# A change to a kernel

A Trainium2 kernel in raw Bass. Each change is traced through the code before it is run; then its result is given, and at the end why.

## The inputs

From the reference program:

~~~python
D_MODEL = 1024
BATCH = 1
SEQ = 512
DEPTH = 1
MIX_DIM = D_MODEL
RWKV_HEADS = 8
RWKV_HEAD_DIM = 64
RWKV_DIM = RWKV_HEADS * RWKV_HEAD_DIM
LORA_W = 64
LORA_A = 64
LORA_G = 128
DIFF_HEADS = 4
DIFF_HEAD_DIM = 64
DIFF_DIM = DIFF_HEADS * 2 * DIFF_HEAD_DIM
RWKV_COLS = 3 * RWKV_DIM + LORA_W + LORA_A + LORA_G
DIFF_COLS = 3 * DIFF_DIM
IN_COLS = RWKV_COLS + DIFF_COLS
Q_BLOCK = 128
D_FF = 2816
CONV_WIDTH = 3
DECAY_SCALE = math.exp(-0.5)
RWKV_LN_EPS = 64e-5
NORM_EPS = 1e-6
SUBLN_EPS = 1e-5
NEG_INF = -1e30
D_CONV = D_MODEL // 2
D_POOL = D_MODEL // 2
D_SC = D_MODEL // 2
CONV_A_K = 31
SC_K = 3
POOL_WINDOWS = (2, 4, 8, 16)
N_POOL_GROUPS = len(POOL_WINDOWS)
POOL_GROUP_DIM = D_POOL // N_POOL_GROUPS
POOL_OUT_DIM = D_MODEL // N_POOL_GROUPS
MAX_WINDOW = max(POOL_WINDOWS)
N_BRANCH = 3
PROJ_SPLITS = (D_CONV, 2 * D_CONV, 2 * D_CONV + D_POOL, 2 * D_CONV + D_POOL + D_SC,
               2 * D_CONV + D_POOL + 2 * D_SC, 2 * D_CONV + D_POOL + 3 * D_SC)
def setup_inputs(seed=0):
    out = dict(first_inputs(seed))
    for name, value in second_inputs(seed + 1).items():
        if name != "x":
            out[name + "_2"] = value
    return out
def setup_inputs(seed=0):
    import zlib
    import numpy as np
    out = dict(_drawn_inputs(seed))
    spreads = {}
    factors = {'k_k': 6.963,
     'ln_x_b': 4.177,
     'lambda_q1': 5.401,
     'conv_b': 2.723,
     'norm_mix_g_2': 3.634,
     'conv_a_b_2': 21.926,
     'ln_a_g_2': 34.076,
     'ln_a_b_2': 30.727,
     'pool_scale_2': 7.391,
     'norm_x_g_2': 8.0,
     'norm_mem_g_2': 8.0,
     'norm_ffn_g_2': 4.288,
     'b_rg_2': 29.867,
     'b_re_2': 49.485,
     'norm_f_g_2': 7.901}
    for name, (base, spread) in spreads.items():
        noise = np.random.default_rng([zlib.crc32(name.encode()), seed]).standard_normal(out[name].shape)
        drawn = base * np.exp(spread * noise) if base else spread * noise
        out[name] = __import__('jax').numpy.asarray(drawn.astype(out[name].dtype))
    for name, factor in factors.items():
        out[name] = (out[name] * factor).astype(out[name].dtype)
    return out
~~~

## The kernel

This version passes the check below. Parts that the changes do not touch are left out, as marked.

~~~python
import math
from contextlib import ExitStack
import concourse.bass as bass
from concourse import mybir
F32 = mybir.dt.float32
F32R = mybir.dt.float32r
ALU = mybir.AluOpType
ACT = mybir.ActivationFunctionType
AX = mybir.AxisListType
P = 128
D = 1024
S = 512
# ... lines 13 to 48 left out
CCOLS = [("ident", P), ("ones", P), ("blk", P), ("eps", 8), ("alibi", S), ("mask_nr", 2 * HD), ("mask_lv", LEVELS * HD),
         ("reset", S), ("spare", S), ("id64", HD), ("invcnt", 4 * POOL_PAD), ("rank", 4),
# ... lines 51 to 67 left out
def build(nc, xT, memT, wstream, params, consts, lora, poolw, normf, out):
    with ExitStack() as ctx:
# ... lines 70 to 160 left out
        YD = [nc.dram_tensor(f"YD{h}", (4, 4, P, S), F32, kind="Internal").ap() for h in range(2)]
# ... lines 162 to 173 left out
        most = at("most", [2], ar + 57 * KB + 384)
# ... lines 175 to 207 left out
        def cs(name, a=0, b=None):
            o, w = CO[name]
            return cst[:, o + a:o + (w if b is None else b)]
        def pr(name, a, b=None):
            o, _ = PO[name]
            return par[:, o + a:o + (a + 1 if b is None else b)]
        ident, ones, blk = cs("ident"), cs("ones"), cs("blk")
        loaded = [sem(f"loaded{i}") for i in range(RING)]
        in_x, in_xb, in_mem = sem("in_x"), sem("in_xb"), sem("in_mem")
        in_par, in_rest = sem("in_par"), sem("in_rest")
        hi_done, split_done = sem("hi_done"), sem("split_done")
        acc_ready, evac, ev_used = sem("acc_ready"), sem("evac"), sem("ev_used")
        sq_ready, sq_used = sem("sq_ready"), sem("sq_used")
        st_sum, sd_ready, rs_ready, rb_ready = sem("st_sum"), sem("sd_ready"), sem("rs_ready"), sem("rb_ready")
        xn_ready, x_ready = sem("xn_ready"), sem("x_ready")
        dchain, achain = sem("dchain"), sem("achain")
        names = ("lam_dot lora_act at_sc at_mx at_e at_p at_t at_te at_o at_sq at_ss at_sd at_done rk_up rk_upg "
                 "rk_sig rk_g rk_kk rk_cum rk_ksq rk_kss rk_kmx rk_ksd rk_exp rk_hat rk_bsum rk_bonus rk_tok "
                 "rk_toke rk_nr rk_ak rk_q rk_qm rk_t rk_tm rk_tt rk_tte rk_x rk_xe rk_wu rk_wue rk_z rk_zs rk_gh "
                 "rk_gs rk_hs rk_s rk_st rk_y rk_ys rk_y1 rk_mu rk_d rk_dsq rk_var op_n op_hi la_rr la_sp rk_sd "
                 "rk_vr rk_vs rk_kr rk_ks at_rr at_sp rk_done mixed gelu_done hid_ready acc_added ch_ready la_in "
                 "la_mu la_d la_sq la_sum la_var la_sd la_y la_act ac_ready p_mm mg_ready mem_ready xs_sc xs_mx "
                 "xs_e xs_p xs_t xs_te xs_o xs_hi xs_done rt_lg rt_sub rt_exp final_ready stored fchain f_tok "
                 "f_toke f_mask f_count f_flag f_g f_idx f_tx f_xh f_xl f_silu f_hid f_ht f_hh f_hl f_y f_ye "
                 "xf_ready fs_ready y_out0 y_out1 in_row0 in_row1 in_row2 in_row3 rx_hi rx_lo rx_g f_w").split()
        s = {n: sem(n) for n in names}
        def in_beats(main, side, pairs=4):
            for ct in range(pairs):
                for beat in BEATS:
                    if beat in main:
                        main[beat](ct)
                    for name in SIDE.get(beat, ()):
                        if name in side:
                            side[name](ct + 1)
                        elif name[:-1] in side and name[-1].isdigit():
                            side[name[:-1]](TT * ct + int(name[-1]))
                        elif "head_" + name in side:
                            side["head_" + name](ct)
        def g_bank(k, banks):
            return 2 + k % 2 if banks == 2 else k % 4
        def merged(m):
            return (MGa if m < 4 else MGb)[:, m % 4, :]
        def x_bank(u):
            return (mb[:, 0, 0:N_MEM], mb[:, 1, 0:N_MEM], acc[:, 2, 0:N_MEM])[u % 3]
        def bank(hh, x):
            return (mb if hh else acc)[:, x if hh else 2 + x, :]
        def turn_bank(hh):
            return acc[:, 1 - hh, 0:TT * HD]
        def hp(c):
            return slice(HD * c, HD * c + HD)
        block = ctx.enter_context(nc.Block())
        @block.sync
        def _(sp):
            first = CO["alibi"][0]
            sp.dma_start(XT[:, 0:4, :], xT[:, 0:4, :]).then_inc(in_x, 16)
            sp.dma_start(XT[:, 4:8, :], xT[:, 4:8, :]).then_inc(in_xb, 16)
            sp.dma_start(cst[:, 0:first], consts[:, 0:first]).then_inc(in_par, 16)
            sp.dma_start(par[:, :], params).then_inc(in_par, 16)
            for n in range(RING):
                sp.dma_start(raw[:, n, :], wstream[n]).then_inc(loaded[n], 16)
            sp.dma_start(cst[:, first:], consts[:, first:]).then_inc(in_rest, 16)
            sp.dma_start(lor[:, :, :], lora).then_inc(in_rest, 16)
            sp.dma_start(pw[:, :, :], poolw).then_inc(in_rest, 16)
            def load(n, slot, used=None):
                sp.wait_ge(acc_ready, TILES_TO[n - RING] if used is None else used)
                src = wstream[n] if isinstance(n, int) else wstream[bass.ds(n, 1)].rearrange("a p n -> p (a n)")
                sp.dma_start(raw[:, slot, :], src).then_inc(loaded[slot], 16)
            def load_range(a, b):
                assert (b - a) % RING == 0
                tiles = TILES_TO[a] - TILES_TO[a - RING]
                assert all(TILES_TO[n] - TILES_TO[n - RING] == tiles for n in range(a, b - RING))
                with sp.Fori(0, (b - a) // RING) as i:
                    for j in range(RING):
# ... lines 281 to 286 stand in the diff
            load(14, 2)
            load(15, 3)
            sp.wait_ge(s["rk_done"], 4)
            sp.dma_start(XT[:, :, :], xT).then_inc(in_xb, 16)
            load_range(16, 64)
            for n in range(64, 78):
                load(n, n % RING)
            sp.wait_ge(s["p_mm"], KT)
            sp.dma_start(MT[:, :, :], memT).then_inc(in_mem, 16)
            sp.dma_start(NF[:, :], normf).then_inc(in_rest, 16)
            for n in range(78, 86):
                load(n, n % RING)
            load_range(86, 102)
            load(102, 2)
            for t in range(TT):
                sp.wait_ge(s["f_toke"], 2 * t + 2)
                sp.dma_start(XD[t * P:(t + 1) * P, :], HN[:, t, :]).then_inc(s["stored"], 16)
            load_range(103, 147)
            for t in range(TT):
                sp.wait_ge(s["final_ready"], t + 1)
                sp.dma_start(out[t * P:(t + 1) * P, :], XTK[:, t, :]).then_inc(s["stored"], 16)
            sp.wait_ge(s["stored"], 32 * TT)
        @block.gpsimd
        def _(pool):
            for n in POOL_LOW:
                slot = n % RING
                pool.wait_ge(hi_done, n + 1)
                if n:
                    pool.wait_ge(split_done, n)
                nc.gpsimd.tensor_tensor(wl[:, slot].rearrange("p a b c -> p (a b c)"), raw[:, slot, :],
                                        wh[:, slot].rearrange("p a b c -> p (a b c)").bitcast(F32),
                                        ALU.subtract).then_inc(split_done, 1)
            pool.wait_ge(s["stored"], 16 * TT)
            for g in range(4):
                for e in range(4):
                    pool.wait_ge(s["f_idx"], 4 * g + e + 1)
                    if g:
                        pool.wait_ge(s["f_tx"], 4 * (g - 1) + e + 1)
                    at_row = bass.IndirectOffsetOnAxis(rows_in[:, 4 * g + e:4 * g + e + 1], 0)
# ... lines 326 to 332 stand in the diff
                    for x in range(2):
                        at_row = bass.IndirectOffsetOnAxis(rows_out[:, x, t:t + 1], 0)
                        nc.gpsimd.indirect_dma_start(YG[x][:, t, :], None, YD[h].rearrange("g e p d -> (g e p) d"),
                                                     at_row).then_inc(s[f"in_row{t}"], 16)
        @block.tensor
        def _(pe):
            mm = nc.tensor.matmul
            def mm3(out_, a, b, start, stop):
                mm(out_, a[0], b[0], start=start, stop=False)
                mm(out_, a[0], b[1], start=False, stop=False)
                return mm(out_, a[1], b[0], start=False, stop=stop)
            def begin_block(n, t, tiles=2):
                pe.wait_ge(split_done, n + 1)
                for j in range(tiles):
                    if not isinstance(t, int) or t + j >= 4:
                        pe.wait_ge(evac, t + (j - 3))
            def block_tiles(n, t, slot, bank, xs=(XH, XL), kt=KT, ns=S, need=None):
                begin_block(n, t)
                for k in range(kt):
                    if need is not None:
                        pe.wait_ge(need[0], need[1] + k)
                    for j in range(2):
                        last = mm3(acc[:, (bank + j) % 4, 0:ns], (wh[:, slot, k, j, :], wl[:, slot, k, j, :]),
                                   (xs[0][:, k, 0:ns], xs[1][:, k, 0:ns]), k == 0, k == kt - 1)
                        if k == kt - 1:
                            last.then_inc(acc_ready, 1)
            def stage_blocks(name, count, need, xs=(XH, XL), ns=S, start=0):
                for b in range(start, start + count):
                    n, t = B0[name] + b, T0[name] + 2 * b
                    block_tiles(n, t, n % RING, t % 4, xs, ns=ns, need=need if b == start else None)
            def token_tiles(n, t, xs, lots):
                begin_block(n, t)
                for j, toks in enumerate(lots):
                    for c, tok in enumerate(toks):
                        for k in range(KT):
                            last = mm3(acc[:, (t + j) % 4, c * 256:(c + 1) * 256],
                                       (xs[0][:, k, tok * P:(tok + 1) * P], xs[1][:, k, tok * P:(tok + 1) * P]),
                                       (wh[:, n % RING, k].rearrange("p a b -> p (a b)"),
                                        wl[:, n % RING, k].rearrange("p a b -> p (a b)")), k == 0, k == KT - 1)
                    last.then_inc(acc_ready, 1)
            def norm_sums(r, nt=TT):
                pe.wait_ge(sq_used, KT * (r + 1))
                for t in range(nt):
                    last = mm(mb[:, 0, t:t + 1], sqa[:, t * P:(t + 1) * P], ones[:, 0:1], start=True, stop=True)
                last.then_inc(st_sum, 1)
            def norm_spread(r, nt=TT):
                pe.wait_ge(rs_ready, r + 1)
                for t in range(nt):
                    last = mm(mb[:, 1, t * P:(t + 1) * P], rs[:, t:t + 1].to_broadcast([P, P]), ident,
                              start=True, stop=True)
                last.then_inc(rb_ready, 1)
            def norm(r):
                if r in SUMMED:
                    pe.wait_ge(evac, {2: T0["ffn"], 4: T0["mix"]}[r])
                    for m in range(KT):
                        pe.wait_ge(sq_ready, KT * r + m + 1)
                        for t in range(TT):
                            last = mm(acc[:, t, 0:1], sq[:, m % 2, t * P:(t + 1) * P], ones[:, 0:1],
                                      start=(m == 0), stop=(m == KT - 1))
                        last.then_inc(sq_used, 1)
                else:
                    norm_sums(r)
                norm_spread(r)
            pe.wait_ge(in_par, 32)
            norm(0)
            stage_blocks("in", 11, (xn_ready, 1))
            for b in (11, 12):
                token_tiles(B0["in"] + b, T0["in"] + 2 * b, (XH, XL), ((0, 1), (2, 3)))
            def scores(u):
                h, i = divmod(u, TT)
                if u == 0:
                    pe.wait_ge(evac, 26)
# ... lines 405 to 429 left out
            def head_spread(h):
                pe.wait_ge(s["at_rr"], h + 1)
                for t in range(TT):
                    last = mm(mb[:, 2, t * P:(t + 1) * P], hn[:, t:t + 1].to_broadcast([P, P]), ident,
# ... lines 434 to 440 left out
            def pair_spread(dst, src):
                for t in range(TT):
                    for hh in range(2):
                        last = mm(dst[HD * hh:HD * hh + HD, t * P:(t + 1) * P],
                                  src[:, t, hh:hh + 1].to_broadcast([P, HD]), ident, start=True, stop=True)
                return last
            def up(ct):
                if ct == 0:
                    pe.wait_ge(evac, 26)
                    pe.wait_ge(in_rest, 48)
# ... lines 451 to 659 left out
            for b in range(4):
# ... lines 661 to 671 left out
                elif b == 2:
                    pe.wait_ge(s["la_rr"], 1)
                    for y in range(TT):
                        last = mm(mb[:, 1, y * P:(y + 1) * P], hn[:, y:y + 1].to_broadcast([P, P]), ident,
# ... lines 676 to 739 left out
            def spread_gate(i, e):
# ... lines 741 to 744 left out
                for t in range(TT):
                    last = mm(mb[:, 2 + e % 2, t * P:(t + 1) * P], gcur[:, t, e:e + 1].to_broadcast([P, P]), ident,
# ... lines 747 to 856 left out
        def _(act):
            actv = nc.scalar.activation
            chain_n = [0]
            def link(ins):
                chain_n[0] += 1
                ins.then_inc(achain, 1)
                act.wait_ge(achain, chain_n[0])
# ... lines 864 to 890 left out
            def norm_root(r, nt=TT, preload=True):
                if preload:
                    actv(sml[:, 60:61], cs("eps", 0, 1), ACT.Sqrt)
# ... lines 894 to 899 left out
                actv(sd[:, 0:nt], sums, ACT.Sqrt, bias=cs("eps", 0, 1), scale=1.0 / D).then_inc(sd_ready, 1)
# ... lines 901 to 953 left out
            def head_root(h):
                act.wait_ge(s["at_ss"], h + 1)
                actv(hn, mb[:, 2, 0:TT], ACT.Sqrt, bias=cs("eps", 1, 2), scale=1.0 / P).then_inc(s["at_sd"], 1)
# ... lines 957 to 1014 left out
            def var(ct):
                act.wait_ge(s["rk_var"], ct + 1)
                actv(vn, acc[:, 2, 0:2 * TT].rearrange("p (t h) -> p t h", h=2), ACT.Sqrt, bias=cs("eps", 2, 3),
# ... lines 1018 to 1089 left out
            for b in range(4):
# ... lines 1091 to 1101 left out
                elif b == 1:
                    actv(sml[:, 60:61], cs("eps", 0, 1), ACT.Sqrt)
                    act.wait_ge(s["la_var"], 1)
                    actv(hn, mb[:, 1, 0:TT], ACT.Sqrt, bias=cs("eps", 0, 1),
# ... lines 1106 to 1151 left out
                    actv(XRH[:, m, :], XT[:, m, :], ACT.Copy).then_inc(s["rx_hi"], 1)
                    square(56 + m, XT[:, m, :])
            def x_gained(b):
                for m in (2 * b, 2 * b + 1):
                    actv(XTG[:, m, :], XT[:, m, :], ACT.Copy, scale=pr("norm_ffn", m)).then_inc(s["rx_g"], 1)
            def x_turned(u):
                h, i = divmod(u, TT)
                act.wait_ge(s["xs_t"], u + 1)
                if i == 0 and h:
                    act.wait_ge(s["xs_o"], 2 * h)
                actv(PTx[:, :, i * P:(i + 1) * P], mb[:, 2 + u % 2, 0:2 * P].rearrange("p (a b) -> p a b", a=2),
                     ACT.Copy).then_inc(s["xs_te"], 1)
            x_exp(0)
            for u in range(4 * TT):
                if u + 1 < 4 * TT:
                    x_exp(u + 1)
                x_turned(u)
                if u % TT == TT - 1:
                    h = u // TT
                    for v in range(2):
                        act.wait_ge(s["xs_o"], 2 * h + v + 1)
                        actv(XH[:, 2 * h + v, :], acc[:, v, :], ACT.Copy).then_inc(s["xs_hi"], 1)
            for b in range(4):
                ahead(B0["xo"] + b)
                for m in (2 * b, 2 * b + 1):
                    take_s(T0["xo"] + m, E0["xo"] + m)
                if b:
                    x_parts(b - 1)
                    x_gained(b - 1)
            x_parts(3)
            actv(sml[:, 60:61], cs("eps", 0, 1), ACT.Sqrt)
            act.wait_ge(s["rt_lg"], 1)
            actv(LGT[:, :], mb[:, 2, :], ACT.Copy).then_inc(s["rt_exp"], 1)
            norm_root(7, preload=False)
            x_gained(3)
            actv(sml[:, 61:62], cs("eps", 0, 1), ACT.Exp)
            def slots_upper(i, e):
                act.wait_ge(s["f_tx"], i * 4 + (e + 1))
                for h in range(2):
                    actv(XH[:, 4 * h:4 * h + 4, e * P:(e + 1) * P], acc[:, 2 + h, :].rearrange("p (k c) -> p k c", k=4),
                         ACT.Copy).then_inc(s["f_xh"], 1)
            def gathered(i, last=False):
                n0, t0 = B0["moe"], T0["moe"]
                def next_block(b):
                    if last:
                        ahead(n0 + 36 + b)
                    else:
                        ahead(n0 + b, i)
                def hidden_upper(b):
                    act.wait_ge(s["f_ht"], i * 8 + (b + 1))
                    actv(GHH[:, b, :], mb[:, 2 + b % 2, 0:P], ACT.Copy).then_inc(s["f_hh"], 1)
                for b in range(8):
                    act.wait_ge(acc_ready, i * 24 + (t0 + 2 * b + 2))
                    actv(tmp[:, b % 2, 0:P], acc[:, b % 2, 0:P], ACT.Silu).then_inc(s["f_silu"], 1)
                    if b:
                        hidden_upper(b - 1)
                    next_block(b + 1)
                    if b % 2 and not last:
                        slots_upper(i + 1, b // 2)
                    elif b % 2:
                        if b == 1:
                            act.wait_ge(s["stored"], 16 * TT)
                        for h in range(2):
                            act.wait_ge(s["f_tok"], 8 + b + h)
                            actv(XTK[:, b // 2, 512 * h:512 * h + 512], acc[:, 2 + h, :],
                                 ACT.Copy).then_inc(s["f_toke"], 1)
                hidden_upper(7)
                if last:
                    actv(sml[:, 63:64], cs("eps", 0, 1), ACT.Sqrt)
                for b in range(4):
                    h, c = b // 2, slice(256 * (b % 2), 256 * (b % 2) + 256)
# ... lines 1223 to 1229 stand in the diff
                    act.wait_ge(acc_ready, i * 24 + (t0 + 16 + 2 * b + 2))
                    actv(YB[:, h, 2:4, c], mb[:, 2 * (b % 2) + 1, :].rearrange("p (e c) -> p e c", e=2),
                         ACT.Copy).then_inc(s["f_ye"], 1)
                    if b % 2:
                        act.wait_ge(s["f_ye"], i * 8 + (2 * b + 3))
                        dst = YD[h][i] if isinstance(i, int) else \
                            YD[h][bass.ds(i, 1)].rearrange("a e p d -> (a e) p d")
                        act.dma_start(dst.rearrange("e p d -> p e d"), YB[:, h]).then_inc(s[f"y_out{h}"], 16)
                    if b == 3:
                        next_block(12)
            for x in range(2):
                a, e = ((1, 2), (11, 12))[x]
                act.wait_ge(s["rt_sub"], 1 + x)
                actv(rt[:, e, :], rt[:, a, :], ACT.Exp).then_inc(s["rt_exp"], 1)
                for q in range(3 * x, 3 + 5 * x):
                    t, half = q // 2, q % 2
                    if q == 0:
                        act.wait_ge(rs_ready, 8)
                    act.wait_ge(s["f_tok"], q + 1)
                    actv(HN[:, t, 512 * half:512 * half + 512], mb[:, 2 + q % 2, :], ACT.Copy,
                         scale=rs[:, t:t + 1]).then_inc(s["f_toke"], 1)
            act.wait_ge(s["f_flag"], 1)
            crowded = act.value_load(flag[0:1, 0:1])
            def row_sums(first, per):
                for t in range(TT):
                    act.wait_ge(s["xf_ready"], first + per * (t + 1))
                    link(actv(sq[:, :, :].rearrange("p a b -> p (a b)"), XTK[:, t, :], ACT.Square,
                              accum_out=fss[:, t:t + 1]))
                    link(actv(fsd[:, t:t + 1], fss[:, t:t + 1], ACT.Sqrt, bias=cs("eps", 0, 1), scale=1.0 / D))
                    act.nop().then_inc(s["fs_ready"], 1)
            chained = chain_n[0]
            with act.If(crowded > 0):
                for k in range(KT):
                    operand_upper(7, k)
                with act.Fori(0, 3) as i:
                    group("moe", i, 8)
                group("moe", 3, 8)
                actv(sml[:, 63:64], cs("eps", 0, 1), ACT.Sqrt)
                for q in range(8):
                    t, half = q // 2, q % 2
                    act.wait_ge(s["f_tok"], q + 9)
                    actv(XTK[:, t, 512 * half:512 * half + 512], acc[:, 2 + q % 2, :],
                         ACT.Copy).then_inc(s["xf_ready"], 1)
                row_sums(0, 2)
            chain_n[0] = chained
# ... lines 1275 to 1282 stand in the diff
                with act.Fori(0, 3) as i:
                    gathered(i)
                gathered(3, last=True)
                row_sums(0, 1)
        @block.vector
        def _(dve):
            v = nc.vector
            state = {"sem": dchain, "base": 0, "n": 0}
            def link(ins):
                state["n"] += 1
                ins.then_inc(state["sem"], 1)
                dve.wait_ge(state["sem"], state["base"] + state["n"])
            def loop(count, per, body):
                b, n = state["base"], state["n"]
                with dve.Fori(0, count) as i:
                    state["base"], state["n"] = i * per + (b + n), 0
                    body(i)
                    assert state["n"] == per, state["n"]
                state["base"], state["n"] = b, n + count * per
            def add_squares(q, w=S):
                dve.wait_ge(sq_ready, q + 1)
                if q % KT == 0:
                    v.tensor_copy(sqa[:, 0:w], sq[:, q % 2, 0:w]).then_inc(sq_used, 1)
                else:
                    dve.wait_ge(sq_used, q)
                    v.tensor_tensor(sqa[:, 0:w], sqa[:, 0:w], sq[:, q % 2, 0:w], ALU.add).then_inc(sq_used, 1)
            def norm_recip(r, nt=TT):
                dve.wait_ge(sd_ready, r + 1)
                v.reciprocal(rs[:, 0:nt], sd[:, 0:nt]).then_inc(rs_ready, 1)
            def split(src, hi, lo, done):
                link(v.tensor_copy(hi, src))
                v.tensor_tensor(lo, src, hi.bitcast(F32), ALU.subtract).then_inc(done, 1)
            def operand(r, gname):
                dve.wait_ge(rb_ready, r + 1)
                if r:
                    dve.wait_ge(xn_ready, OPERANDS[r])
                for k in range(KT + 1):
                    if k < KT:
                        if k >= 2:
                            dve.wait_ge(xn_ready, OPERANDS[r] + k - 1)
                        v.scalar_tensor_tensor(out=tmp[:, k % 2, :], in0=XT[:, k, :], scalar=pr(gname, k),
                                               in1=mb[:, 1, :], op0=ALU.mult, op1=ALU.mult).then_inc(s["op_n"], 1)
                    if k:
                        dve.wait_ge(s["op_hi"], OPERANDS[r] + k)
                        v.tensor_tensor(XL[:, k - 1, :], tmp[:, (k - 1) % 2, :], XH[:, k - 1, :].bitcast(F32),
                                        ALU.subtract).then_inc(xn_ready, 1)
            def residual(r, gname):
                dve.wait_ge(rb_ready, r + 1)
                for m in range(KT):
                    link(v.scalar_tensor_tensor(out=tmp[:, m % 2, :], in0=Fo[:, m, :], scalar=pr(gname, m),
                                                in1=mb[:, 1, :], op0=ALU.mult, op1=ALU.mult))
                    v.tensor_tensor(XT[:, m, :], XT[:, m, :], tmp[:, m % 2, :], ALU.add).then_inc(x_ready, 1)
            def low(n, i=0):
                dve.wait_ge(hi_done, i * 12 + (n + 1))
                if n - 1 in POOL_LOW:
                    dve.wait_ge(split_done, n)
                slot = n % RING
                v.tensor_tensor(wl[:, slot].rearrange("p a b c -> p (a b c)"), raw[:, slot, :],
                                wh[:, slot].rearrange("p a b c -> p (a b c)").bitcast(F32),
                                ALU.subtract).then_inc(split_done, 1)
            lowered = [3]
            def lows(n):
                while lowered[0] <= n:
                    low(lowered[0])
                    lowered[0] += 1
            link(v.memset(ev[:, :, 0:2], 0.0))
            for k in range(KT):
                add_squares(k)
            norm_recip(0)
            dve.wait_ge(in_par, 32)
            operand(0, "ln_attn_pre")
            dsts = [LO[:, :], GLO[:, :]] + [K[:, c, :] for c in range(4)] + [R[:, c, :] for c in range(4)] \
# ... lines 1355 to 1363 left out
            dve.wait_ge(in_rest, 48)
# ... lines 1365 to 1376 left out
            def att_max(u):
# ... lines 1378 to 1383 left out
                for c in range(2):
                    link(v.scalar_tensor_tensor(out=SC[:, u % 2, c, 0:w], in0=cs("alibi", S - w, S), scalar=slope,
# ... lines 1386 to 1405 left out
            def decay(ct):
                if ct < 4:
# ... lines 1408 to 1411 left out
                    link(v.tensor_tensor_scan(W[:, 2, :], cs("reset"), W[:, 0, :], 0.0, ALU.mult, ALU.add))
# ... lines 1413 to 1418 left out
            def pc_of(ct):
                a = Wt[ct % 2][:, 6, :].rearrange("p (c j) -> p c j", c=NCH)
                return a[:, :, HD - 1:HD].to_broadcast([P, NCH, HD])
# ... lines 1422 to 1465 left out
            def masked(dst, hh, x):
                mask = cs("mask_nr").unsqueeze(1).to_broadcast([P, TT, P])
# ... lines 1468 to 1471 left out
            def lv(l):
                return cs("mask_lv", l * HD, (l + 1) * HD).unsqueeze(1).to_broadcast([P, TT, HD])
            def nr(ct):
                for hh in range(2):
# ... lines 1476 to 1479 left out
                    v.tensor_tensor(Tm[:, hh], Qm[:, hh], cs("id64").unsqueeze(1).to_broadcast([P, TT, HD]),
# ... lines 1481 to 1496 left out
            def gh(ct):
                GT, ST, HS = GTt[ct % 2], STt[ct % 2], HSt[ct % 2]
                link(v.tensor_tensor(GT[:, :, :], cs("id64").unsqueeze(1).to_broadcast([P, NCH, HD]), pc_of(ct),
# ... lines 1500 to 1574 left out
            def group(name, i, hidden, last=False):
# ... lines 1576 to 1614 left out
                for m in range(KT):
# ... lines 1616 to 1618 left out
                    v.nop().then_inc(ev_used, 1)
# ... lines 1620 to 1625 left out
                    if last:
                        v.nop().then_inc(s["acc_added"] if name == "ffn" else x_ready, 1)
# ... lines 1628 to 1686 left out
            for g in range(4):
# ... lines 1688 to 1699 left out
                link(v.tensor_tensor(tmp[:, 0, 0:POOL_PAD], cur[:, POOL_PAD:2 * POOL_PAD],
                                     cs("invcnt", g * POOL_PAD, (g + 1) * POOL_PAD), ALU.mult))
# ... lines 1702 to 1756 left out
            def add_tile(name, m):
                dve.wait_ge(evac, T0[name] + m + 1)
                link(v.tensor_tensor(XT[:, m, :], XT[:, m, :], ev[:, (E0[name] + m) % 4, 2:S + 2], ALU.add))
                v.nop().then_inc(ev_used, 1)
                v.nop().then_inc(x_ready, 1)
# ... lines 1762 to 1818 left out
            for m in range(KT):
                add_tile("xo", m)
                if m == 0:
                    link(v.tensor_copy(uptor[:, :], cs("upto")))
                    link(v.tensor_copy(onesr[:, :], ones))
                    link(v.tensor_copy(tokr[:, :, :], cs("token").rearrange("p (t x) -> p t x", t=TT)))
# ... lines 1825 to 1835 left out
            def route():
                r = lambda j: rt[:, j, :].rearrange("p (t c) -> p t c", t=TT)
                red = lambda j: rt[:, j, 0:TT]
                wide = lambda j: rt[:, j, 0:TT].unsqueeze(2).to_broadcast([P, TT, 4])
                rank = cs("rank").unsqueeze(1).to_broadcast([P, TT, 4])
# ... lines 1841 to 1855 left out
                link(v.tensor_tensor(lg[:, :, :], acc[:, :, 0:20], rs.unsqueeze(2).to_broadcast([P, TT, 20]), ALU.mult))
                link(v.tensor_tensor(lg[:, :, :], lg[:, :, :],
                                     pr("b_router", 0, 20).unsqueeze(1).to_broadcast([P, TT, 20]), ALU.add))
# ... lines 1859 to 1862 left out
                for t in range(TT):
                    link(v.tensor_tensor(rt3[:, t], lg[:, t, 4:20].rearrange("p (g e) -> p g e", g=4),
                                         rt[:, 5, 4 * t:4 * t + 4].unsqueeze(2).to_broadcast([P, 4, 4]), ALU.mult))
# ... lines 1866 to 1876 left out
                v.tensor_tensor(chosen[:, :, :, :], r(6).unsqueeze(1).to_broadcast([P, 4, TT, 4]),
                                r(5).rearrange("p t g -> p g t").unsqueeze(3).to_broadcast([P, 4, TT, 4]),
                                ALU.mult).then_inc(s["f_mask"], 1)
                dve.wait_ge(s["f_mask"], 1)
                link(v.tensor_tensor(r(6), r(6), r(12), ALU.mult))
                link(v.tensor_tensor(r(6), r(6), wide(20), ALU.mult))
                link(v.tensor_tensor(wtwo[:, 0, :], red(14), red(20), ALU.mult))
                link(v.tensor_tensor(wtwo[:, 1, :], red(17), red(20), ALU.mult))
                for g in range(4):
                    link(v.tensor_tensor(gateg[:, g], r(6), r(5)[:, :, g:g + 1].to_broadcast([P, TT, 4]), ALU.mult))
            def place(g):
                link(v.tensor_copy(pcur[:, :, :], posn[:, g]))
                for e in range(5):
                    if e < 4:
                        v.tensor_tensor(G1[:, :, e, :], cs("count").unsqueeze(1).to_broadcast([P, TT, P]),
                                        pcur[:, :, e:e + 1].to_broadcast([P, TT, P]),
                                        ALU.is_equal).then_inc(s["f_g"], 1)
                    if e:
                        dve.wait_ge(s["f_count"], 4 * g + e + 1)
                        n = 4 * g + e - 1
                        v.tensor_copy(rows_in[:, n:n + 1], mb[:, (e - 1) % 2, 2 * n:2 * n + 1]).then_inc(s["f_idx"], 1)
            def find_slots():
                r = lambda j: rt[:, j, :].rearrange("p (t c) -> p t c", t=TT)
                by_e = rt3[:, :, :, :].rearrange("p t g e -> p g t e")
                base = cs("base").rearrange("p (g e) -> p g e", g=4).unsqueeze(2).to_broadcast([P, 4, TT, 4])
                link(v.tensor_tensor(by_e, posn[:, :, :, :], base, ALU.add))
                link(v.tensor_tensor(by_e, by_e, r(5).rearrange("p t g -> p g t").unsqueeze(3).to_broadcast([P, 4, TT, 4]),
                                     ALU.mult))
                link(v.tensor_reduce(r(7), rt3[:, :, :, :].rearrange("p t g e -> p t e g"), AX.X, ALU.add))
                for x, hot in enumerate((15, 18)):
                    link(v.tensor_tensor(r(8), r(7), r(hot), ALU.mult))
                    link(v.tensor_reduce(slot_of[:, x, :], r(8), AX.X, ALU.add))
                v.tensor_copy(rows_out[:, :, :], slot_of[:, :, :]).then_inc(s["f_idx"], 1)
            def slots_lower(i, e):
                for h in range(2):
                    dve.wait_ge(s["f_xh"], i * 8 + (2 * e + h + 1))
                    dst = slice(4 * h, 4 * h + 4), slice(e * P, (e + 1) * P)
                    v.tensor_tensor(XL[:, dst[0], dst[1]], acc[:, 2 + h, :].rearrange("p (k c) -> p k c", k=4),
                                    XH[:, dst[0], dst[1]].bitcast(F32), ALU.subtract).then_inc(s["f_xl"], 1)
            def gathered(i, last=False):
                def hidden_lower(b):
                    dve.wait_ge(s["f_hh"], i * 8 + (b + 1))
                    v.tensor_tensor(GHL[:, b, :], mb[:, 2 + b % 2, 0:P], GHH[:, b, :].bitcast(F32),
                                    ALU.subtract).then_inc(s["f_hl"], 1)
                for b in range(8):
                    dve.wait_ge(s["f_silu"], i * 8 + (b + 1))
                    v.tensor_tensor(tmp[:, b % 2, P:2 * P], acc[:, b % 2, P:2 * P], tmp[:, b % 2, 0:P],
                                    ALU.mult).then_inc(s["f_hid"], 1)
                    low_moe(b + 3, i)
                    if b:
                        hidden_lower(b - 1)
                    if b % 2 and not last:
                        slots_lower(i + 1, b // 2)
                low_moe(11, i)
                hidden_lower(7)
                for b in range(3):
                    low_moe(12 + b, i)
            def weighted(h, t):
                dve.wait_ge(s[f"in_row{t}"], 32 * h + 96)
                c = slice(h * S, (h + 1) * S)
                for x in range(2):
                    ins = v.scalar_tensor_tensor(out=XTK[:, t, c], in0=YG[x][:, t, :], scalar=wtwo[:, x, t:t + 1],
                                                 in1=XTK[:, t, c], op0=ALU.mult, op1=ALU.add)
                    if x == 0:
                        link(ins)
                ins.then_inc(s["xf_ready" if h else "f_w"], 1)
            def final(t):
                dve.wait_ge(s["fs_ready"], t + 1)
                link(v.reciprocal(fsd[:, t:t + 1], fsd[:, t:t + 1]))
                v.scalar_tensor_tensor(out=XTK[:, t, :], in0=XTK[:, t, :], scalar=fsd[:, t:t + 1], in1=NF[:, :],
                                       op0=ALU.mult, op1=ALU.mult).then_inc(s["final_ready"], 1)
            norm_recip(7)
            route()
            dve.wait_ge(s["f_count"], 1)
# ... lines 1951 to 1957 stand in the diff
            dve.wait_ge(in_rest, 64)
            with dve.If(crowded > 0):
                dve.wait_ge(s["stored"], 16 * TT)
                v.nop().then_inc(s["f_idx"], 17)
                for g in range(4):
                    for e in range(4):
# ... lines 1964 to 1971 stand in the diff
                    if h == 0:
                        v.nop().then_inc(s["f_w"], TT)
                operand(7, "norm_ffn")
                loop(3, 16 + 8, lambda i: group("moe", i, 8))
                group("moe", 3, 8, last=True)
                for t in range(TT):
                    final(t)
            with dve.Else():
                before = dict(state)
                state.update(sem=s["fchain"], base=0, n=0)
                place(0)
                place(1)
                find_slots()
                for e in range(4):
                    slots_lower(0, e)
                    if e < 2:
                        place(2 + e)
                loop(3, 0, gathered)
                gathered(3, last=True)
                for t in range(TT):
                    weighted(0, t)
                for t in range(TT):
                    weighted(1, t)
                    if t:
                        final(t - 1)
                final(TT - 1)
                state.update(before)
def pack(inputs):
    import numpy as np
    g = {n: np.asarray(a) for n, a in inputs.items()}
    W = {n: g[n][0] for n in ("w_in", "w_out", "w_up", "w_down", "w_in_2", "w_a_out_2", "w_c_out_2", "w_o_2",
                              "w_xq_2", "w_xkv_2", "w_xo_2", "w_e_gate_2", "w_e_up_2", "w_e_down_2")}
    def tile(w, c):
        t = w[:, c:c + P].reshape(-1, P, P).transpose(1, 0, 2)
        if t.shape[1] < KT:
            t = np.concatenate([t, np.zeros((P, KT - t.shape[1], P), t.dtype)], axis=1)
        return t
    tiles = []
    order = [12 * P, 13 * P] + [c * P for c in (4, 5, 6, 7, 0, 1, 2, 3, 8, 9, 10, 11)] \
        + [c * P for c in range(14, 26)]
    tiles += [tile(W["w_in"], c) for c in order]
    tiles += [tile(W["w_out"], m * P) for m in range(KT)]
    for a, b in ((0, 8), (8, 16), (16, 22)):
        for h in range(a, b):
            tiles += [tile(W["w_up"], h * P), tile(W["w_up"], D_FF + h * P)]
        tiles += [tile(W["w_down"][a * P:b * P], m * P) for m in range(KT)]
    w2 = W["w_in_2"]
    for c in range(4):
        tiles += [tile(w2, c * P), tile(w2, 512 + c * P)]
    for c in range(4):
        tiles += [tile(w2, o + c * P) for o in (2560, 1536, 2048)]
    tiles += [tile(w2, 1024 + c * P) for c in range(4)]
    def pair(w, m):
        return np.concatenate([tile(w, m * P)[:, :4], tile(w, (m + 1) * P)[:, :4]], axis=1)
    for q in range(2):
        tiles += [pair(W["w_c_out_2"], 4 * q), pair(W["w_c_out_2"], 4 * q + 2)]
        for m in range(4 * q, 4 * q + 4):
            tiles += [tile(w2, 3072 + x * D + m * P) for x in (2, 1)]
    tiles += [tile(w2, 3072 + m * P) for m in range(KT)]
    tiles += [pair(W["w_a_out_2"], m) for m in range(0, KT, 2)]
    tiles += [tile(W["w_o_2"], m * P) for m in range(KT)]
    tiles += [tile(W["w_xkv_2"], m * P) for m in range(2 * KT)]
    tiles += [tile(W["w_xq_2"], m * P) for m in range(KT)]
    tiles += [tile(W["w_xo_2"], m * P) for m in range(KT)]
    down = W["w_e_down_2"].reshape(-1, D)
    for q in range(4):
        for e in range(4 * q, 4 * q + 4):
            for c in range(2):
                tiles += [tile(W["w_e_gate_2"][e], c * P), tile(W["w_e_up_2"][e], c * P)]
        tiles += [tile(down[q * D:(q + 1) * D], m * P) for m in range(KT)]
    ws = np.stack(tiles).reshape(NBLK, 2, P, KT, P).transpose(0, 2, 3, 1, 4)
    ws = np.ascontiguousarray(ws).reshape(NBLK, P, BLK)
# ... lines 2044 to 2079 left out
def constants():
# ... lines 2081 to 2088 left out
    tab = {
        "ident": i == j, "ones": np.ones((P, P)), "blk": same, "alibi": np.where(c <= i, c - i, -1e30),
        "mask_nr": np.concatenate([ih < jh, ih <= jh], axis=1), "spare": np.zeros((P, S)),
# ... lines 2092 to 2110 left out
~~~

## The check

Each version is built for the chip and then run in the instruction-level simulator with its race detector on. The run must end, and the outputs must be finite and agree with the reference within bounds. A version can fail by a data race, a semaphore race, a deadlock, NaN or inf, wrong values, a read of memory that it has not written, or a refusal by the build. The simulator fills memory that was never written with NaN and refuses most reads of bytes that still belong to an earlier tile. The race detector takes semaphore waits and drains, with what follows from them, as order. Queue order serves between TensorE's matmuls and transposes, except in the row-tile case below; on another engine it does not order a compute instruction's write after an earlier compute instruction's read, whatever the distance. It also counts as data races, when nothing orders them, two engines on one PSUM bank and 32-partition quadrant, reads included; two matmuls from different row tiles of one tiling mode into one bank and quadrant; and two Pool instructions in which different Q7 cores both read or both write the same 16 partitions, the cores being counted from each operand's start partition. A wait on an engine's compute instruction covers its earlier compute instructions. Most reads of SBUF or PSUM bytes last written under another tensor's name are refused, padding included.

## Change 1, to the kernel above

~~~diff
--- before.py
+++ after.py
@@ -281,6 +281,11 @@
                         load(i * RING + (a + j), (a + j) % RING, i * tiles + TILES_TO[a + j - RING])
             load_range(RING, 12)
             load(12, 0)
+            sp.wait_ge(in_rest, 48)
+            for h in range(2):
+                for g in range(4):
+                    sp.dma_start(YD[h][g].rearrange("e p d -> p e d"),
+                                 cs("spare").unsqueeze(1).to_broadcast([P, 4, S])).then_inc(s[f"y_out{h}"], 16)
             sp.wait_ge(s["rk_done"], 3)
             load(13, 1)
             sp.wait_ge(s["rk_y"], 4)
@@ -326,7 +331,7 @@
                     nc.gpsimd.indirect_dma_start(XSL[:, e, :], None, XD, at_row).then_inc(s[f"in_row{e}"], 16)
             pool.wait_ge(s["f_idx"], 17)
             for h in range(2):
-                pool.wait_ge(s[f"y_out{h}"], 16 * 5)
+                pool.wait_ge(s[f"y_out{h}"], 16 * 8)
                 for t in range(TT):
                     if h:
                         pool.wait_ge(s["f_w"], t + 1)
@@ -1223,7 +1228,7 @@
                     if b:
                         next_block(8 + b)
                     if b % 2 == 0:
-                        act.wait_ge(s[f"y_out{h}"], i * 16 + 16)
+                        act.wait_ge(s[f"y_out{h}"], i * 16 + 64)
                     act.wait_ge(s["f_y"], i * 4 + (b + 1))
                     actv(YB[:, h, 0:2, c], mb[:, 2 * (b % 2), :].rearrange("p (e c) -> p e c", e=2),
                          ACT.Copy).then_inc(s["f_ye"], 1)
@@ -1275,8 +1280,6 @@
             with act.Else():
                 ahead(B0["moe"])
                 act.nop().then_inc(s["f_ye"], 1)
-                act.nop().then_inc(s["y_out0"], 16)
-                act.nop().then_inc(s["y_out1"], 16)
                 actv(sml[:, 62:63], cs("eps", 0, 1), ACT.Silu)
                 for e in range(4):
                     slots_upper(0, e)
@@ -1951,7 +1954,7 @@
             v.tensor_tensor(posn[:, :, :, :], mb[:, 0, 0:TT * 16].rearrange("p (t g e) -> p g t e", t=TT, g=4),
                             chosen[:, :, :, :].bitcast(F32), ALU.mult)
             link(v.tensor_reduce(most[:, 0:1], mb[:, 0, TT * 16:TT * 16 + 16], AX.X, ALU.max))
-            link(v.tensor_scalar(most[:, 1:2], most[:, 0:1], P + 0.5, None, ALU.is_gt))
+            link(v.tensor_scalar(most[:, 1:2], most[:, 0:1], 0.5, None, ALU.is_gt))
             v.tensor_copy(flag[:, :], most[:, 1:2]).then_inc(s["f_flag"], 1)
             dve.wait_ge(s["f_flag"], 1)
             crowded = dve.value_load(flag[0:1, 0:1])
@@ -1964,8 +1967,8 @@
                         dve.wait_ge(s[f"in_row{e}"], 16 * g + 16)
                     if g < 3:
                         v.nop().then_inc(s["f_tx"], 4)
-                v.nop().then_inc(s["y_out0"], 16 * 5)
-                v.nop().then_inc(s["y_out1"], 16 * 5)
+                v.nop().then_inc(s["y_out0"], 16 * 4)
+                v.nop().then_inc(s["y_out1"], 16 * 4)
                 for h in range(2):
                     for t in range(TT):
                         dve.wait_ge(s[f"in_row{t}"], 32 * h + 96)
~~~

### Trace

1. The diff, hunk by hunk.
   - SP: after `load(12, 0)`, a wait `in_rest >= 48`, then eight DMAs from `cs("spare")` into `YD[h][g]`, four for each `y_out{h}`.
   - Pool: the wait before the `YD` gathers goes from 80 to 128.
   - ACT `gathered`: the wait before `YB` is written goes from `i * 16 + 16` to `i * 16 + 64`.
   - ACT Else: the two nops that added 16 to each `y_out{h}` are gone.
   - DVE: the threshold for `most[:, 1:2]` goes from 128.5 to 0.5.
   - DVE If: the nops on `y_out{h}` go from 80 to 64.

2. Source of the new DMAs. `CCOLS` puts "spare" after "alibi", so it arrives with `cst[:, first:]`, the first increment of `in_rest`. The `lora` and `poolw` loads follow. Those are 3 * 16 = 48. The fourth increment, for `NF`, is issued only after the `p_mm` wait, later on SP, so 48 cannot be reached by it with a constant load missing. The table holds `np.zeros((P, S))` for "spare". The printed lines show no write into that slice. Addresses of overlaid tensors are left out.

3. Shapes. `YD[h]` is (4, 4, 128, 512) and `YD[h][g]` is (4, 128, 512), so the rearrange gives [128, 4, 512]. The source is [128, 512], unsqueezed and broadcast to [128, 4, 512]. Dim 0 remains the partition and the middle step is 0. The Trainium skill's DMA page allows a source to repeat and forbids only a repeated destination element. Each destination element is named once. Runs are 512 floats and dim 0 is 128, so descriptors per engine are far below 65,535. Both sides are F32, so there is no cast on the SP queue.

4. Does SP block there? The 48 depend only on DMAs SP has already issued with no later dependency. SP then issues eight copies without waiting for them and goes on to `rk_done >= 3`. No other engine must act for this wait to end.

5. Semaphore sums for `y_out0` when the flag is 0. Prefill gives 64. At `i = 0` ACT waits for 64, exactly the four prefills. Its DMA makes 80, which is what `i = 1` awaits. At `i = 3` the wait is 112 after three DMAs, and its DMA makes 128. Pool waits for 128. The same holds for `y_out1`. Four DMAs share one semaphore, but no wait stands at an intermediate value of those four; the full count, which is the Trainium skill's condition for all data having landed, is required each time.

6. Overwrites in `YD` on that path: ACT's write to `YD[h][0]` could meet the prefill. The wait for 64 precedes the `YB` copy and the DMA, so the write is ordered after all four fills.

7. What does the threshold do? `most[:, 0:1]` is the largest of sixteen counts. With 512 tokens routed, some count is at least 1, so `is_gt 0.5` gives 1 and `crowded > 0` always holds. The run takes the If branches, and the sums of step 5 are never exercised. ACT reads the same `flag` after `f_flag >= 1`, so both engines agree. PE's branch is left out; it has its own use of the flag there.

8. Sums with the flag at 1. Prefill gives 64 and the DVE nop gives 64, in either order. Pool waits for 128, the whole total, so it passes only when both the nop and all four DMAs are in. ACT's waits on `y_out` lie in `gathered`, which is not run. Could the DVE nop stand in for a missing prefill? No: 64 from the nop plus 48 from three fills is 112.

9. Pool's unconditional work in this branch. DVE waits for `stored >= 64`, then adds 17 to `f_idx`. At `g = 0` Pool issues four `XD` gathers. DVE waits for `in_row{e} >= 16` and adds 4 to `f_tx`; at `g = 1` Pool needs 1 to 4. At `g = 3` Pool needs 9 to 12, and f_tx is 12 after three additions. `in_row` ends at 64. Then `h = 0` adds two gathers per t: 96, which DVE awaits at `32 * 0 + 96`. DVE adds TT = 4 to `f_w`, Pool's `h = 1` runs, and `in_row{t}` reaches 128, awaited at `32 + 96`. No cycle.

10. What do those last gathers read? In this branch ACT never writes `YD`. Without the fill they would read DRAM that nothing wrote. With `y_out{h} >= 128` they read zeros in all four g blocks. `YG` is then unused, because `weighted` is in Else. The fill closes that read.

11. Index tables. `rows_in` and `rows_out` are written in `place` and `find_slots`, both in Else only. In the If branch the gathers still use them. Do they hold written, in-range values? No initialisation is printed, and the stretches beside the other router setup (lines 1825 to 1835, 1841 to 1855) are left out. This stays open: the printed lines neither supply nor exclude a writer.

12. Dense path on ACT and DVE. `operand(7, "norm_ffn")` is issued by DVE after all gathers have landed, and `operand_upper(7, k)` has its counterpart in it, though its body is left out. `loop(3, 24, ...)` plus the last group gives four groups. ACT does the same four. SP's `load_range(103, 147)` relies on `acc_ready`; the gathered form counts 24 tiles per group, and the dense one has 2 * 8 + 8 = 24.

13. Tail. ACT copies eight halves into `XTK` on `f_tok` 9 to 16, each adding 1 to `xf_ready`. `row_sums(0, 2)` waits for 2, 4, 6, 8. Each t then raises `fs_ready` only after linked waits, and `final(t)` waits for `t + 1` before it scales `XTK`. SP stores on `final_ready`. The `stored` total of 128 is met by four `XD` and four `out` DMAs.

14. Values. Dense evaluation of every expert weighted by `gateg` gives the same sum as gathering chosen tokens, since the unchosen gates are zero. `gateg` is computed in `route()` before the branch, so it exists on both paths. The reset of `chain_n[0]` and `before = dict(state)` affect only code placement in Else.

15. Weighing. All printed counts balance and no certain fault appears. The riskiest new access is Pool's gather from `YD` in the always-taken branch; `pool.wait_ge(s[f"y_out{h}"], 16 * 8)` with the four zero fills closes it. The remaining doubts are the unseen writer of `rows_in` and `rows_out`, which would show as a read of unwritten memory, and the unseen dense PE code. The forecast is a pass through the dense branch.

Verdict before the run: it passes the check (chance of passing: 70 in 100).

### Result

The version passed the check.

## Why change 1 passed

A near version produced NaN or inf:

~~~text
NonfiniteError: YD0 has 65536 nan elements, 100% of the runs that the gather moves
~~~

From that version to this one:

~~~diff
--- before.py
+++ after.py
@@ -282,4 +282,9 @@
             load_range(RING, 12)
             load(12, 0)
+            sp.wait_ge(in_rest, 48)
+            for h in range(2):
+                for g in range(4):
+                    sp.dma_start(YD[h][g].rearrange("e p d -> p e d"),
+                                 cs("spare").unsqueeze(1).to_broadcast([P, 4, S])).then_inc(s[f"y_out{h}"], 16)
             sp.wait_ge(s["rk_done"], 3)
             load(13, 1)
@@ -327,5 +332,5 @@
             pool.wait_ge(s["f_idx"], 17)
             for h in range(2):
-                pool.wait_ge(s[f"y_out{h}"], 16 * 5)
+                pool.wait_ge(s[f"y_out{h}"], 16 * 8)
                 for t in range(TT):
                     if h:
@@ -1224,5 +1229,5 @@
                         next_block(8 + b)
                     if b % 2 == 0:
-                        act.wait_ge(s[f"y_out{h}"], i * 16 + 16)
+                        act.wait_ge(s[f"y_out{h}"], i * 16 + 64)
                     act.wait_ge(s["f_y"], i * 4 + (b + 1))
                     actv(YB[:, h, 0:2, c], mb[:, 2 * (b % 2), :].rearrange("p (e c) -> p e c", e=2),
@@ -1276,6 +1281,4 @@
                 ahead(B0["moe"])
                 act.nop().then_inc(s["f_ye"], 1)
-                act.nop().then_inc(s["y_out0"], 16)
-                act.nop().then_inc(s["y_out1"], 16)
                 actv(sml[:, 62:63], cs("eps", 0, 1), ACT.Silu)
                 for e in range(4):
@@ -1965,6 +1968,6 @@
                     if g < 3:
                         v.nop().then_inc(s["f_tx"], 4)
-                v.nop().then_inc(s["y_out0"], 16 * 5)
-                v.nop().then_inc(s["y_out1"], 16 * 5)
+                v.nop().then_inc(s["y_out0"], 16 * 4)
+                v.nop().then_inc(s["y_out1"], 16 * 4)
                 for h in range(2):
                     for t in range(TT):
~~~

The threshold `0.5` sends the run into the `crowded > 0` branch. Pool's gathers stand outside the branch and still read `YD[h]`, while the printed stores into `YD` by ACT are only in `gathered`, on the Else side. This is where it could break most easily.

The near version had the same gathers and no fill. DVE's nops alone supplied `16 * 5` = 80, exactly Pool's wait, so the semaphores balanced over DRAM that nothing had written. Its message counts 65536 NaN elements in `YD0`, which is 128 rows of 512, one gather's worth.

Here SP copies `cs("spare")`, which is `np.zeros((P, S))`, into all four `YD[h][g]` of both halves. Each half gets 4 * 16 = 64 from the fills and 64 from DVE's nop. Pool waits for `16 * 8` = 128, the whole sum, so every fill has landed. `in_rest >= 48` covers the constants before the fills read them.

The deciding rule comes from the check's NaN filling and the message: a gather may not move unwritten values, even into `YG`, which this branch never uses. In the kernel before the change the threshold was `P + 0.5`; likely its run took Else, where ACT stored `YD` first.

On a chip. No chip run of this version is shown, and a pass in the simulator leaves that open.

The trace in hindsight. The forecast was right. Step 10 decided it: the gathers run in both branches and the fill is their only writer in this one; step 8's total of 128 orders them. Step 14 is false where it says the resets "affect only code placement in Else": `chain_n[0] = chained` sets the values ACT's links wait for, and `state.update(sem=s["fchain"], base=0, n=0)` changes the semaphore and the count `n` of DVE's links. The verdict does not rest on it. Step 11's doubt is settled for this run: the index tables raised no refusal, though their writer remains left out. The dense PE code (steps 7 and 12) and the zero gates (step 14) rested on left-out lines; the pass supports them. The Else sums of step 5 are very likely not run.

To carry over. When a change forces a branch, list the transfers outside it that still run and find who writes their source on that branch; semaphore additions by nops balance the waits but write no data.
